# A change to a kernel

A Trainium2 kernel in raw Bass. Each change is traced through the code before it is run; then its result is given, and at the end why.

## The inputs

From the reference program:

~~~python
D_MODEL = 1024
BATCH = 1
SEQ = 256
DEPTH = 1
CHUNK = 64
N_META = 16
Q_BLOCK = 128
ROPE_THETA = 10000.0
NORM_EPS = 1e-6
NEG_INF = -1e30
FOX_HEADS = 8
FOX_HEAD_DIM = 64
DSA_HEADS = 8
Q_RANK = 256
KV_RANK = 128
QK_NOPE_DIM = 64
QK_ROPE_DIM = 32
V_HEAD_DIM = 64
IDX_HEADS = 4
IDX_HEAD_DIM = 64
IDX_ROPE_DIM = 32
IDX_TOPK_MAX = 256
N_EXPERTS = 32
TOP_K = 4
D_EXPERT = D_MODEL
SWIGLU_ALPHA = 1.702
SWIGLU_LIMIT = 7.0
EXPERT_BLOCK = 128
FOX_WIDTH = FOX_HEADS * FOX_HEAD_DIM
DSA_WIDTH = DSA_HEADS * V_HEAD_DIM
IN_SPLITS = (FOX_WIDTH, FOX_WIDTH, FOX_WIDTH, FOX_HEADS, Q_RANK, KV_RANK, QK_ROPE_DIM, IDX_HEAD_DIM, IDX_HEADS, D_MODEL, D_MODEL)
D_IN = sum(IN_SPLITS)
kernel_name = 'hybrid_fox_dsa_moe_meta_layer'
_drawn_inputs = setup_inputs
def setup_inputs(seed: int = 0) -> dict:
    key = jax.random.key(seed)
    ks = jax.random.split(key, 24)
    f32 = jnp.float32
    L = DEPTH
    def nrm(k, shape, scale):
        return jax.random.normal(k, shape, f32) * scale
    def gain(k, shape):
        return 1.0 + 0.02 * jax.random.normal(k, shape, f32)
    return {
        'x': nrm(ks[0], (BATCH, SEQ, D_MODEL), 1.0),
        'meta_tokens': nrm(ks[1], (N_META, D_MODEL), 1.0),
        'norm_mix_g': gain(ks[2], (L, D_MODEL)),
        'w_in': nrm(ks[3], (L, D_MODEL, D_IN), D_MODEL ** -0.5),
        'b_forget': nrm(ks[4], (L, FOX_HEADS), 0.1),
        'q_norm_g': gain(ks[5], (L, Q_RANK)),
        'w_uq': nrm(ks[6], (L, Q_RANK, DSA_HEADS * (QK_NOPE_DIM + QK_ROPE_DIM)), Q_RANK ** -0.5),
        'kv_norm_g': gain(ks[7], (L, KV_RANK)),
        'w_uk': nrm(ks[8], (L, DSA_HEADS, QK_NOPE_DIM, KV_RANK), KV_RANK ** -0.5),
        'w_uv': nrm(ks[9], (L, DSA_HEADS, KV_RANK, V_HEAD_DIM), KV_RANK ** -0.5),
        'w_qidx': nrm(ks[10], (L, Q_RANK, IDX_HEADS * IDX_HEAD_DIM), Q_RANK ** -0.5),
        'kidx_ln_g': gain(ks[11], (L, IDX_HEAD_DIM)),
        'kidx_ln_b': nrm(ks[12], (L, IDX_HEAD_DIM), 0.02),
        'w_branch_a': nrm(ks[13], (L, FOX_WIDTH, D_MODEL), FOX_WIDTH ** -0.5),
        'w_branch_b': nrm(ks[14], (L, DSA_WIDTH, D_MODEL), DSA_WIDTH ** -0.5),
        'w_out': nrm(ks[15], (L, D_MODEL, D_MODEL), D_MODEL ** -0.5),
        'norm_ffn_g': gain(ks[16], (L, D_MODEL)),
        'w_router': nrm(ks[17], (L, D_MODEL, N_EXPERTS), D_MODEL ** -0.5),
        'b_router': nrm(ks[18], (L, N_EXPERTS), 0.01),
        'w_gate_up': nrm(ks[19], (L, N_EXPERTS, D_MODEL, 2 * D_EXPERT), D_MODEL ** -0.5),
        'b_gate_up': nrm(ks[20], (L, N_EXPERTS, 2 * D_EXPERT), 0.01),
        'w_down': nrm(ks[21], (L, N_EXPERTS, D_EXPERT, D_MODEL), D_EXPERT ** -0.5),
        'b_down': nrm(ks[22], (L, N_EXPERTS, D_MODEL), 0.01),
        'norm_final_g': gain(ks[23], (D_MODEL,)),
    }
def setup_inputs(seed=0):
    import zlib
    import numpy as np
    out = dict(_drawn_inputs(seed))
    spreads = {}
    factors = {'kv_norm_g': 3.241, 'b_gate_up': 8.0, 'b_down': 8.0, 'norm_final_g': 2.904}
    for name, (base, spread) in spreads.items():
        noise = np.random.default_rng([zlib.crc32(name.encode()), seed]).standard_normal(out[name].shape)
        drawn = base * np.exp(spread * noise) if base else spread * noise
        out[name] = jnp.asarray(drawn.astype(out[name].dtype))
    for name, factor in factors.items():
        out[name] = (out[name] * factor).astype(out[name].dtype)
    return out
~~~

## The kernel

This version passes the check below. Parts that the changes do not touch are left out, as marked.

~~~python
import concourse.bass as bass
from concourse import mybir
from contextlib import ExitStack
P = 128
D = 1024
SEQ = 256
META = 16
KEYS = META + SEQ
CH = D // P
HEADS = 8
HD = 64
NOPE, ROPE = 64, 32
# ... lines 13 to 16 left out
EXPERTS, TOPK = 32, 4
ARENA = 32352
CAP = 64
PAIRS = EXPERTS // 2
RCOLS = EXPERTS + 2
# ... lines 22 to 24 left out
TAKEN = -3e38
C_QA, C_KA, C_VA, C_MID = 0, 512, 1024, 1536
MID = 8 + QRANK + KVRANK + ROPE + ID + IH
# ... lines 28 to 33 left out
K_ID, K_LT, K_ONE, K_FM, K_CM, K_IOTA, K_COS, K_SIN = 0, 128, 256, 384, 656, 928, 992, 1040
K_THR = 1088
KCOLS = 1092
SLOT = 2048
NSLOT = 8
MIX_LOADS = 24
GU_ROWS = 4
DN_ROWS = 2 * GU_ROWS
EWIDTH = GU_ROWS * 2 * D
ESLOT = 2 * NSLOT * SLOT // EWIDTH
GU_LOADS = CH // GU_ROWS
EXPERT_LOADS = GU_LOADS + 1
PASS_LOADS = EXPERTS * EXPERT_LOADS
PASS_USES = PASS_LOADS // ESLOT
QUARTERS = 4
QWIDTH = EWIDTH // QUARTERS
UNROLL = 2
TURN_LOADS = 2 * UNROLL * EXPERT_LOADS
TURN_USES = TURN_LOADS // ESLOT
TURNS = PAIRS // UNROLL
KEPT_TURN = 5
PIECE = 512
KEPT_FROM = (1, 2)
KEPT_PIECES = [(GU_ROWS - j) * 2 * D // PIECE for j in KEPT_FROM]
KEPT_BASE = (KEPT_PIECES[1], 0)
# ... lines 59 to 65 stand in the diff
BIAS_TURN = KEPT_TURN + 1
LAST_READ = [("mid", 2)] * 2 + [("ka", 1), ("ka", 3), ("qa", 1), ("qa", 3)] + [("va", 2)] * 2 \
    + [("gate", 2 * m + 1) for m in range(8)] + [("ba", 3)] * 2 + [("bb", 3)] * 2 \
# ... lines 69 to 71 left out
def mixer_jobs():
# ... lines 73 to 99 left out
    jobs += [("hT", 0, 0), ("hT", 0, 1), ("hT", 1, 0), ("hT", 1, 1)]
    return jobs
# ... lines 102 to 108 stand in the diff
          norm_final_g, consts, out):
    f32, i32 = mybir.dt.float32, mybir.dt.int32
# ... lines 111 to 116 stand in the diff
        def sb(name, cols, dt=f32):
            return ctx.enter_context(nc.sbuf_tensor(name, [P, cols], dt))
        def sem(name):
            return ctx.enter_context(nc.semaphore(name))
# ... lines 121 to 124 left out
        biasT = sb("biasT", 16 * EXPERTS)
        wr = sb("wr", CH * EXPERTS)
        bfor = sb("bfor", HEADS)
        brt = sb("brt", EXPERTS)
        st = sb("st", 64)
        rk = sb("rk", 8 * EXPERTS)
        gates = sb("gates", 2 * EXPERTS)
# ... lines 132 to 136 left out
        at = [0]
        def take(n):
            at[0] += n
            assert at[0] <= ARENA, at[0]
# ... lines 141 to 166 left out
        at[0] = tail = 15936
# ... lines 168 to 180 left out
        assert at[0] - tail >= NSLOT * SLOT
        more = arena[:, tail:tail + NSLOT * SLOT]
# ... lines 183 to 193 left out
        gain = pr[0:GU_LOADS, 0:GU_ROWS * P]
# ... lines 195 to 201 left out
        at[0] = 0
        hs = take(2 * D).rearrange("p (t n) -> p t n", t=2)
# ... lines 204 to 210 stand in the diff
            take(PIECE)
        small = at[0]
# ... lines 213 to 216 left out
        gz = take(2 * EXPERTS).rearrange("p (t e) -> p t e", t=2)
# ... lines 218 to 222 left out
        at_merged = min(n for n, a in enumerate(kept_at) if a >= merged_end)
        assert at[0] <= tail and kept_at[at_freed] <= freed and kept_at[at_freed + 1] < merged_end
        assert at_merged >= KEPT_BASE[0]
        bdn = arena[0:EXPERTS, kept_at[at_merged]:kept_at[at_merged] + D]
        pickgT = wr[:]
        fold = rk[:, 160:192]
        parts = [biasT[:, t * P:(t + 1) * P] for t in range(2)]
# ... lines 230 to 235 stand in the diff
        gfin = more[:, 3 * D:4 * D]
        ident = kst[:, K_ID:K_ID + P]
# ... lines 238 to 245 left out
        psum = ctx.enter_context(nc.psum_tensor("psum", [P, 8 * 512], f32))
        bank = [psum[:, n * 512:(n + 1) * 512] for n in range(8)]
        def banks(a, b):
            return psum[:, a * 512:b * 512]
        s_x = [sem(f"x_tile{t}_loaded") for t in range(3)]
# ... lines 251 to 255 left out
        s_bias = sem("biases_loaded")
        s_mixw = sem("small_mixer_weights_loaded")
        s_btf = sem("biases_transposed")
        s_bT = sem("biases_in_sbuf")
        s_late = sem("late_vectors_loaded")
        s_wr = sem("router_loaded")
        s_gfin = sem("final_gain_loaded")
# ... lines 263 to 270 stand in the diff
                          for n in range(ESLOT) for q in range(QUARTERS - 1)}
        s_eighth = sem("first_eighth_of_first_slot_used")
        s_seventh = sem("seventh_eighth_of_last_load_loaded")
        filled = [sem(f"bank{n}_filled") for n in range(ROT)]
        emptied = [sem(f"bank{n}_emptied") for n in range(ROT)]
# ... lines 276 to 310 left out
        s_rp = sem("router_partial_sums_ready")
        s_rc = sem("router_partial_sums_in_sbuf")
# ... lines 313 to 320 stand in the diff
        s_mask = sem("router_mask_ready")
        s_np = sem("pass_count_ready")
# ... lines 323 to 339 left out
        s_low = sem("features_of_even_expert_out_of_psum")
# ... lines 341 to 358 left out
        def job_bank(name):
            return bank[JOB[name] % ROT]
        def fill_begin(pe, name):
            n = JOB[name]
            if n >= ROT:
                pe.wait_ge(emptied[n % ROT], n // ROT)
        def fill_end(last, name):
            last.then_inc(filled[JOB[name] % ROT], 1)
        def wait_filled(eng, name):
            eng.wait_ge(filled[JOB[name] % ROT], JOB[name] // ROT + 1)
        def empty_end(last, name):
            last.then_inc(emptied[JOB[name] % ROT], 1)
        def wait_emptied(eng, name):
            eng.wait_ge(emptied[JOB[name] % ROT], JOB[name] // ROT + 1)
        def slot_done(eng, tb, o):
            idx = GU_LOADS + o
            eng.wait_ge(wide_used[idx % ESLOT], tb * (QUARTERS * TURN_USES) + QUARTERS * (idx // ESLOT + 1))
        def cols(first, n):
            return slice(first, first + n) if isinstance(first, int) else bass.ds(first, n)
        def strided(row, c, j):
            return row.rearrange("q (b p j) -> q b j p", p=P, j=j)[:, c // j, c % j, :]
        def slot(n):
            return ring[:, (n % NSLOT) * SLOT:(n % NSLOT + 1) * SLOT]
        def eslot(k):
            home, n = divmod(k % ESLOT, ESLOT // 2)
            return (ring if home else more)[:, n * EWIDTH:(n + 1) * EWIDTH]
# ... lines 385 to 398 left out
        def _(sp):
            sp.dma_start(h1[:, 0:D], x[0, 0:P, :]).then_inc(s_x[0], 16)
            sp.dma_start(kst[:, 0:P], consts[:, 0:P]).then_inc(s_idn, 16)
            first = slot(0)[:, 0:CH * (MID // 2)].rearrange("p (c n) -> p c n", c=CH)
            half = CH // 2
            sp.dma_start(first[:, 0:half, :], w_in_v[:, 0:half, C_MID:C_MID + MID // 2]).then_inc(s_first, 16)
            sp.dma_start(h1[:, D:2 * D], x[0, P:2 * P, :]).then_inc(s_x[1], 16)
            sp.dma_start(first[:, half:CH, :], w_in_v[:, half:CH, C_MID:C_MID + MID // 2]).then_inc(slot_loaded[0], 16)
# ... lines 407 to 424 left out
            def gate_up_rows(e, part):
                r = part * GU_ROWS * P
                return w_gu[0, cols(e, 1), r:r + GU_ROWS * P, :].rearrange("e (p j) n -> p (e j n)", j=GU_ROWS)
            def down_rows(e):
                return w_dn[0, cols(e, 1), :, :].rearrange("e (p j) n -> p (e j n)", j=DN_ROWS)
            def rows_of(idx_less, e0):
                m, part = divmod(idx_less, EXPERT_LOADS)
                return gate_up_rows(e0 + m, part) if part < GU_LOADS else down_rows(e0 + m - 1)
            def slot_free(idx, base):
                sp.wait_ge(wide_used[idx % ESLOT], base + QUARTERS * (idx // ESLOT))
            def part_of(idx, rows, q0, q1, arrived):
                part = slice(q0 * QWIDTH, q1 * QWIDTH)
                sp.dma_start(eslot(idx)[:, part], rows[:, part]).then_inc(arrived, 16)
            def whole_load(idx, base, e0):
# ... lines 439 to 447 stand in the diff
                            sp.wait_ge(s_eighth, passes + 1)
# ... lines 449 to 460 stand in the diff
                    whole = wide_loaded[idx % ESLOT]
                    slot_free(idx, base)
                    rows = rows_of(idx - GU_LOADS, 1) if left else down_rows(EXPERTS - 1)
                    if left >= HALVES:
                        part_of(idx, rows, 0, QUARTERS, whole)
                    elif left >= ESLOT:
                        part_of(idx, rows, 0, 2, half_loaded[left])
                        part_of(idx, rows, 2, QUARTERS, whole)
                    elif left:
                        for q in range(QUARTERS):
                            part_of(idx, rows, q, q + 1, whole if q == QUARTERS - 1 else quarter_loaded[left, q])
                    else:
                        for q in range(QUARTERS - 1):
                            part_of(idx, rows, q, q + 1, quarter_loaded[left, q])
                        sp.dma_start(eslot(idx)[:, 6 * D:7 * D], rows[:, 6 * D:7 * D]).then_inc(s_seventh, 16)
                        sp.dma_start(eslot(idx)[:, 7 * D:8 * D], rows[:, 7 * D:8 * D]).then_inc(whole, 16)
            def loops_of_loads(b, base, first, last):
                with sp.Fori(first, last) as j:
                    turn = j * (QUARTERS * TURN_USES) + base
                    if not isinstance(b, int):
                        turn = sp.snap(turn)
                    for o in range(TURN_LOADS):
                        whole_load(REFILL_END + o, turn, j * (2 * UNROLL) + 1)
            def whole_pass(b):
                base = b * (QUARTERS * PASS_USES)
                if not isinstance(b, int):
                    base = sp.snap(base)
                first_refill(base, b)
                kept_turn = (KEPT_LOAD[0] - REFILL_END) // TURN_LOADS
                assert (KEPT_LOAD[1] - REFILL_END) // TURN_LOADS == kept_turn
                loops_of_loads(b, base, 0, kept_turn)
                for idx in range(REFILL_END + kept_turn * TURN_LOADS, REFILL_END + (kept_turn + 1) * TURN_LOADS):
                    if idx in KEPT_LOAD:
                        slot_free(idx, base)
                        part_of(idx, rows_of(idx - GU_LOADS, 1), 0, KEPT_FROM[KEPT_LOAD.index(idx)],
                                wide_loaded[idx % ESLOT])
                        continue
                    whole_load(idx, base, 1)
                    if idx == KEPT_LOAD[0] + ESLOT:
                        sp.dma_start(bdn, b_dn[0]).then_inc(s_bdn, 16)
                loops_of_loads(b, base, kept_turn + 1, LOAD_TURNS)
                last_loads(base)
            def mixer_slots_free(first, last):
                for n in range(first, last):
                    job = LAST_READ[MIX_LOADS - NSLOT + n]
                    if job is None:
# ... lines 507 to 509 left out
            def last_slot_ahead():
                rows = gate_up_rows(1, 1)
                part_of(3, rows, 0, 2, s_ahead)
                yield
                part_of(3, rows, 2, 3, s_ahead)
# ... lines 515 to 527 stand in the diff
            sp.dma_start(eslot(2), gate_up_rows(1, 0)).then_inc(wide_loaded[2], 16)
            sp.wait_ge(s_mg, 4)
            kept_pieces(at_merged, sum(KEPT_PIECES), 0)
            ahead = last_slot_ahead()
            mixer_slots_free(4, 6)
            next(ahead)
            sp.wait_ge(s_three, 1)
            next(ahead)
            mixer_slots_free(7, 8)
# ... lines 537 to 554 stand in the diff
                    for n in range(at_freed, at_merged):
                        kept_pieces(n, n + 1, 0)
                    whole_pass(b)
            sp.wait_ge(wide_used[0], n_pass * (QUARTERS * PASS_USES))
            sp.dma_start(gfin, norm_final_g.rearrange("(a n) -> a n", a=1).broadcast_to([P, D])).then_inc(s_gfin, 16)
            for n, col in enumerate(OUT_COLS):
# ... lines 561 to 564 left out
        def _(pool):
# ... lines 566 to 580 left out
            pool.dma_start(wr[:].rearrange("p (b n) -> p b n", b=GU_LOADS),
                           w_router[0].rearrange("(b p j) e -> p b (j e)", p=P, j=GU_ROWS)).then_inc(s_wr, 16)
# ... lines 583 to 591 left out
        def _(sc):
            vector_rows(sc, norm_mix_g, V_MIX, CH, s_vec)
            sc.dma_start(gain,
                         norm_ffn_g.rearrange("a (c n) -> (a c) n", c=GU_LOADS)).then_inc(s_vec, 16)
            sc.wait_ge(s_clear, 1)
            sc.activation(st[:, 60:61], st[:, 61:62], ACT.Sqrt)
            for t, (rows, _) in enumerate(TILES):
# ... lines 599 to 603 left out
            def copy_out(name, dst, src):
                wait_filled(sc, name)
                empty_end(sc.activation(dst, src, ACT.Copy), name)
# ... lines 607 to 683 left out
            def output_tile(n):
                sc.wait_ge(s_pv, 2 * n + 2)
                dst = (oaT if n < 2 else obT)[:, 2 * (n % 2):2 * (n % 2) + 2, :]
                sc.activation(dst, bank[6 + n % 2].rearrange("p (c k) -> p c k", c=2), ACT.Copy).then_inc(s_on, 1)
            for i, (b, t, h) in enumerate(ITEMS):
# ... lines 689 to 704 left out
            for t in range(2):
# ... lines 706 to 712 left out
                sc.activation(hs[:, t, :].rearrange("q (b j p) -> q b j p", p=P, j=GU_ROWS),
                              h1[:, t * D:(t + 1) * D].rearrange("q (b p j) -> q b j p", p=P, j=GU_ROWS),
                              ACT.Copy, scale=st[:, 22 + t:23 + t]).then_inc(s_hs, 1)
            for t in range(2):
# ... lines 717 to 722 stand in the diff
                slot_done(sc, tb, o)
                if read is not None:
                    sc.wait_ge(s_act, read)
                sc.activation(gl.rearrange("q (b j p) -> q b j p", p=P, j=DN_ROWS),
                              banks(home, home + 2).rearrange("q (b p j) -> q b j p", p=P, j=DN_ROWS),
                              ACT.Copy).then_inc(s_gl, 1)
# ... lines 729 to 731 left out
            def pick_out(x, home, dst=pickgT):
                sc.wait_ge(s_pgf, x + 1)
                sc.activation(dst[0:CAP, :], bank[home][0:CAP, 0:2 * P], ACT.Copy)
                sc.activation(dst[CAP:2 * CAP, :], bank[home][0:CAP, 0:2 * P], ACT.Copy).then_inc(s_pgt, 1)
            def down_out(tb, o, home):
                slot_done(sc, tb, o)
                sc.activation(yr, bank[home], ACT.Copy).then_inc(s_y, 1)
            def expert_pair(tb, u, last):
# ... lines 740 to 751 left out
                rows_out(tb, o + 4, 2, a + 2)
                pick_out(a + 1, 7)
# ... lines 754 to 767 stand in the diff
                    for u in range(UNROLL):
                        expert_pair(tb, u, False)
                sc.wait_ge(s_gzf, b + 1)
                sc.activation(gT, bank[1][0:EXPERTS, 0:2 * P], ACT.Copy).then_inc(s_gT, 1)
                with sc.Fori(BIAS_TURN, TURNS - 1) as j:
                    tb = sc.snap(b * TURNS + j)
                    for u in range(UNROLL):
                        expert_pair(tb, u, False)
                tb = sc.snap(b * TURNS + (TURNS - 1))
# ... lines 777 to 779 left out
            for t in range(2):
                sc.wait_ge(s_acc[t], n_pass * EXPERTS)
# ... lines 782 to 788 left out
            for n, col in enumerate(OUT_COLS):
                sc.activation(fin[:, 1, col], fin[:, 1, col], ACT.Copy, scale=st[:, 31:32]).then_inc(s_fin1, 1)
# ... lines 791 to 793 left out
        def _(dve):
            v = nc.vector
            chain = [0]
            def link(ins):
                chain[0] += 1
                ins.then_inc(s_dch, 1)
                dve.wait_ge(s_dch, chain[0])
            def scaled(dst, src, vec, cols):
                return v.tensor_tensor(dst, src, vec.unsqueeze(2).broadcast_to([P] + cols), ALU.mult)
            def rope4(dst1, dst2, x1, x2, c, s, tmp):
# ... lines 804 to 807 left out
                link(v.tensor_tensor(d_, x2, c, ALU.mult))
                v.tensor_tensor(dst1, a, b_, ALU.subtract)
                return v.tensor_tensor(dst2, c_, d_, ALU.add)
            def input_scale(t):
# ... lines 812 to 819 left out
                link(ins)
# ... lines 821 to 832 left out
            def scaled_features(t):
# ... lines 834 to 836 left out
                v.tensor_tensor(xnT[:, :, col:col + rows], xr[:, :, t * P:(t + 1) * P],
                                bank[7 - t][:, 0:P].unsqueeze(1).broadcast_to([P, CH, P]), ALU.mult).then_inc(s_xn, 1)
# ... lines 839 to 890 left out
            v.tensor_tensor(lte, ltri, ident, ALU.add).then_inc(s_lte, 1)
# ... lines 892 to 924 left out
            for t in range(2):
                w = WIDTH[t]
                for h in range(IH):
                    n = t * IH + h
                    wait_emptied(dve, ("dots", t, h))
                    base = cmask[:, KEYS - w:KEYS] if h == 0 else isc[:, t, 0:w]
# ... lines 931 to 941 left out
            for i in range(len(ITEMS) + 2):
# ... lines 943 to 950 left out
                    ins = v.tensor_tensor_reduce(out=sm[:, i % 3, 0:w], in0=job_bank(("S", i))[:, 0:w],
                                                 in1=mask, scale=-scale, scalar=3e38, op0=ALU.add,
                                                 op1=ALU.min, accum_out=st[:, 16 + i % 3:17 + i % 3])
# ... lines 954 to 963 left out
                if i >= 2:
                    k = i - 2
                    _, t, h = ITEMS[k]
# ... lines 967 to 1004 left out
            def gathered_first(n):
                dve.wait_ge(s_gath, n * 2 + 1)
                for k in range(2):
                    scaled(xg[:, 2 * k:2 * k + 2, :], bank[0][:, 256 * k:256 * (k + 1)].rearrange("p (c j) -> p c j", c=2),
                           vT[:, V_FFN + 2 * k:V_FFN + 2 * k + 2], [2, P]).then_inc(s_xg if k else s_xg0, 1)
            def gathered(n, first=0):
                for k in range(first, 2):
                    dve.wait_ge(s_gath, n * 2 + (k + 1))
                    scaled(xg[:, 4 * k:4 * k + 4, :], bank[k].rearrange("p (c j) -> p c j", c=4),
# ... lines 1014 to 1023 left out
            def features_out(t, n):
                name = ("hT", t, n)
                wait_filled(dve, name)
                src = job_bank(name).rearrange("p (c k) -> p c k", c=4)
                empty_end(scaled(hT[:, 4 * n:4 * n + 4, t * P:(t + 1) * P], src,
# ... lines 1029 to 1036 left out
            def partial_sums_out(t):
                dve.wait_ge(s_rp, t + 1)
                v.tensor_copy(parts[t], bank[7 - t][:, 256:256 + P]).then_inc(s_rc, 1)
            def choose(t):
                dve.wait_ge(s_rt, t + 1)
                link(v.scalar_tensor_tensor(lg[:, t, :], bank[7 - t][:, 0:EXPERTS], st[:, 22 + t:23 + t],
                                            brt[:], ALU.mult, ALU.add))
                link(v.max(st[:, 40:48], lg[:, t, :]))
                link(v.match_replace(wk[:, 32 * t:32 * t + 32], st[:, 36:44], lg[:, t, :], TAKEN))
# ... lines 1046 to 1049 left out
            def rank_tile(t):
                dve.wait_ge(s_rank, t + 1)
                v.scalar_tensor_tensor(rk3[:, t, 0:EXPERTS], bank[7][:, 64 + 32 * t:96 + 32 * t], RANK0,
                                       msk[:, 32 * t:32 * t + 32], ALU.add, ALU.mult).then_inc(s_rkt, 1)
                dve.wait_ge(s_rkt, t + 1)
# ... lines 1055 to 1062 stand in the diff
            add_projected(1, 0)
            features_out(0, 1)
            row_scale(0)
# ... lines 1066 to 1069 left out
            rank_tile(0)
            features_out(1, 1)
            row_scale(1)
# ... lines 1073 to 1079 stand in the diff
            v.tensor_copy(npi[:], st[:, 49:50]).then_inc(s_np, 1)
            dve.wait_ge(s_np, 1)
            n_pass = dve.value_load(npi[0:1, 0:1], min_val=1, max_val=SEQ // CAP)
            bias = biasT[:].rearrange("p (m e) -> p m e", e=EXPERTS)
            STEPS, FIRST_STEPS = 3, 1 + 4 + 4
            TURN_STEPS = 2 * UNROLL * STEPS
            PASS_STEPS = FIRST_STEPS + (EXPERTS - 1) * STEPS + 1
            def gate_weights(mlink, b):
                dve.wait_ge(s_rex, 2)
                mlink(v.tensor_tensor(ex, ex, msk, ALU.mult))
                mlink(v.tensor_reduce(st[:, 26:28], ex.rearrange("p (t e) -> p t e", t=2), AX.X, ALU.add))
# ... lines 1091 to 1097 stand in the diff
                def mlink(ins):
                    step[0] += 1
                    ins.then_inc(s_moe, 1)
                    dve.wait_ge(s_moe, first + step[0])
# ... lines 1102 to 1111 left out
            def clamped(mlink, x, e, home, read=None, count=None, glu=glu):
                rows = banks(home, home + 2).rearrange("p (m j) -> p m j", m=8)
# ... lines 1114 to 1118 left out
                if read is None:
# ... lines 1120 to 1123 left out
                if read is not None:
                    dve.wait_ge(read, count)
# ... lines 1126 to 1130 left out
            def add_rows(x):
                for t in range(2):
                    dve.wait_ge(s_sc, x * 2 + (t + 1))
                    half = h1[:, t * D:(t + 1) * D]
                    v.tensor_tensor(half, half, banks(4 + 2 * t, 6 + 2 * t), ALU.add).then_inc(s_acc[t], 1)
                for t in range(2):
                    dve.wait_ge(s_acc[t], x + 1)
            def add_last_rows(x, b):
                for t in range(2):
                    for n in range(2):
# ... lines 1141 to 1144 left out
                        part = h1[:, t * D + n * 512:t * D + (n + 1) * 512]
                        ins = v.tensor_tensor(part, part, bank[4 + 2 * t + n], ALU.add)
# ... lines 1147 to 1168 left out
            with dve.Fori(0, n_pass) as b:
# ... lines 1170 to 1172 left out
                v.memset(st[:, 51:52], 0.0).then_inc(s_low, 1)
# ... lines 1174 to 1183 left out
                for t in range(2):
                    dve.wait_ge(s_bm, b * 2 + (t + 1))
                    half = h1[:, t * D:(t + 1) * D]
                    v.tensor_tensor(half, half, banks(4 + 2 * t, 6 + 2 * t), ALU.add).then_inc(s_ba[t], 1)
# ... lines 1188 to 1211 left out
        def _(pe):
            mm = nc.tensor.matmul
            tr = nc.tensor.transpose
            def loaded(n):
                pe.wait_ge(slot_loaded[n % NSLOT], 16 * (n // NSLOT + 1))
            def used(last, n):
                last.then_inc(wide_used[n % ESLOT], 1)
# ... lines 1219 to 1505 left out
            def project(t, n, c0, c1):
# ... lines 1507 to 1509 left out
                for c in range(c0, c1):
# ... lines 1511 to 1514 left out
                    ins = mm(job_bank(name), gaS[:, c, t * P:(t + 1) * P], w[:, n * 512:(n + 1) * 512],
# ... lines 1516 to 1519 left out
            def residual_features(t, n):
                name = ("hT", t, n)
                fill_begin(pe, name)
                wait_emptied(pe, ("out", t, n))
                for c in range(4):
                    ins = tr(job_bank(name)[:, c * P:(c + 1) * P],
                             strided(h1[:, t * D:(t + 1) * D], 4 * n + c, GU_ROWS), ident)
                fill_end(ins, name)
            def route(t, n):
                wait_emptied(pe, ("hT", t, n))
                wrv = wr[:].rearrange("p (c e) -> p c e", c=CH)
                for g in range(4):
                    c = 4 * n + g
                    ins = mm(bank[7 - t][32 * g:32 * g + EXPERTS, 256:256 + P], wrv[:, c, :],
                             hT[:, c, t * P:(t + 1) * P], start=n == 0, stop=n == 1)
                if n == 1:
                    ins.then_inc(s_rp, 1)
            def route_sum(t):
                pe.wait_ge(s_fold, 1)
                pe.wait_ge(s_rc, t + 1)
                mm(bank[7 - t][:, 0:EXPERTS], parts[t], fold, start=True, stop=True).then_inc(s_rt, 1)
            def gather(k):
                for c in range(4):
                    for t in range(2):
                        ins = mm(bank[k][:, c * P:(c + 1) * P], hs[:, t, (4 * k + c) * P:(4 * k + c + 1) * P],
                                 pick[:, t, :], start=t == 0, stop=t == 1)
                ins.then_inc(s_gath, 1)
            def gather_first(t, k, c0=0, c1=4):
                for c in range(c0, c1):
                    ins = mm(bank[k][:, c * P:(c + 1) * P], hs[:, t, (4 * k + c) * P:(4 * k + c + 1) * P],
# ... lines 1550 to 1565 left out
            route(0, 0)
            route(0, 1)
# ... lines 1568 to 1594 stand in the diff
            wait_emptied(pe, last_jobs[0])
# ... lines 1596 to 1612 stand in the diff
                wait_emptied(pe, last_jobs[n])
            def features(x, home):
                pe.wait_ge(s_gl, x + 1)
                for m in range(CH):
                    ins = tr(bank[home + m // 4][:, (m % 4) * P:(m % 4 + 1) * P], gl[:, m * P:(m + 1) * P], ident)
                ins.then_inc(s_tf, 1)
            def arrived(tb, o):
# ... lines 1620 to 1626 stand in the diff
                pe.wait_ge(half_loaded[left], ahead[0])
            def gate_up(tb, o, e, home, fresh, between, before_end, kept=None, ending=False,
                        first_pass_rows=None):
                for c in range(CH):
                    k, j = divmod(c, GU_ROWS)
                    if c == 0 and first_pass_rows is not None:
                        pe.wait_ge(s_xg0, first_pass_rows)
                    elif c == (2 if first_pass_rows is not None else 0) or c == 4:
                        if fresh is not None:
                            pe.wait_ge(s_xg, fresh + (c // 4 + 1))
                    if ending and j == 0:
                        first_half(o + k)
                    if j == (GU_ROWS // 2 if ending else 0):
                        arrived(tb, o + k)
                        if o + k == GU_LOADS - 1 and e == 1:
                            pe.wait_ge(s_ahead, ahead[1])
                    if c == CH - 1:
# ... lines 1644 to 1649 stand in the diff
                    for n in range(2):
                        for h in range(2):
                            part = w[:, h * D + n * 512:h * D + (n + 1) * 512]
# ... lines 1653 to 1658 stand in the diff
                            ins.then_inc(s_eighth, 1)
                    used(ins, idx)
                    if c == 1 and first_pass_rows is not None:
                        gather_first(1, 1)
                    if c == 3 and between is not None:
                        between()
            def pick_rows(x, e, home=7):
                for t in range(2):
                    ins = tr(bank[home][0:CAP, t * P:(t + 1) * P], pickg[:, e, t, :], ident)
                ins.then_inc(s_pgf, 1)
            def down_chunk(c, w, first, last, home=1, rows=glu):
                for n in range(2):
                    ins = mm(bank[home][n * CAP:(n + 1) * CAP, :], rows[:, c * CAP:(c + 1) * CAP],
                             w[:, n * 512:(n + 1) * 512], start=first, stop=last)
                return ins
            def down(tb, o, x, ending=False):
# ... lines 1675 to 1679 left out
                idx = GU_LOADS + o
                for c in range(CH):
                    if ending and c == CH // 2:
                        arrived(tb, o)
                    ins = down_chunk(c, eslot(idx)[:, c * D:(c + 1) * D], c == 0, c == CH - 1)
                    if c % 2 == 1:
                        used(ins, idx)
            def scatter(x, picked=pickgT, each_bank=False):
                pe.wait_ge(s_pgt, x + 1)
                pe.wait_ge(s_y, x + 1)
                for t in range(2):
                    for n in range(2):
                        ins = mm(bank[4 + 2 * t + n], picked[n * CAP:(n + 1) * CAP, t * P:(t + 1) * P],
                                 yr[n * CAP:(n + 1) * CAP, :], start=True, stop=True)
# ... lines 1694 to 1696 left out
            ahead, passes, kept_loads = [None, None], [None], [None]
            def expert_pair(tb, u, ending=False, kept=None):
# ... lines 1699 to 1709 left out
                pe.wait_ge(s_low, g + 1)
# ... lines 1711 to 1723 left out
            def end_part(idx, c, parts, b):
                left, q = PASS_LOADS - 1 - idx, c * QUARTERS // parts
                if c * QUARTERS % parts:
                    if left == 0 and c == CH - 1:
                        pe.wait_ge(wide_loaded[idx % ESLOT], b * (16 * PASS_USES) + 16 * PASS_USES)
                elif left == 0 and q == QUARTERS - 1:
                    pe.wait_ge(s_seventh, ahead[0])
                elif q < QUARTERS - 1:
                    pe.wait_ge(quarter_loaded[left, q], ahead[0])
                else:
                    pe.wait_ge(wide_loaded[idx % ESLOT], b * (16 * PASS_USES) + 16 * PASS_USES)
            def end_down(idx, b, c0, c1, home, rows):
                for c in range(c0, c1):
                    end_part(idx, c, CH, b)
                    ins = down_chunk(c, eslot(idx)[:, c * D:(c + 1) * D], c == 0, c == CH - 1, home, rows)
                    if c % 2 == 1:
                        used(ins, idx)
            def last_pair(tb, b):
# ... lines 1742 to 1744 left out
                first = PASS_LOADS - ESLOT
                pe.wait_ge(s_low, g + 1)
                for c in range(CH):
                    k, j = divmod(c, GU_ROWS)
                    idx = first + k
                    end_part(idx, j, GU_ROWS, b)
                    if c == CH - 1:
                        pe.wait_ge(s_pkg, g + 1)
                    for n in range(2):
                        for h in range(2):
                            ins = mm(bank[2 + n][h * CAP:(h + 1) * CAP, :], xg[:, c, CAP:2 * CAP],
                                     eslot(idx)[:, (2 * j + h) * D + n * 512:(2 * j + h) * D + (n + 1) * 512],
# ... lines 1757 to 1762 left out
                end_down(first + 2, b, 0, CH, 1, glu)
                pe.wait_ge(s_act, x + 2)
                end_down(first + 3, b, 0, CH // 4, 0, glu_end)
                pe.wait_ge(s_lin, g + 1)
                scatter(x)
                end_down(first + 3, b, CH // 4, CH, 0, glu_end)
# ... lines 1769 to 1773 left out
                gather_first(0, 1)
            with pe.Fori(0, n_pass) as b:
# ... lines 1776 to 1789 stand in the diff
                    for u in range(UNROLL):
                        expert_pair(tb, u)
                passes[0] = None
                tb = pe.snap(b * TURNS + KEPT_TURN)
                for u in range(UNROLL):
                    expert_pair(tb, u, False, u)
                for t in range(2):
                    ins = tr(bank[1][0:EXPERTS, t * P:(t + 1) * P], gz[:, t, :], ident)
                ins.then_inc(s_gzf, 1)
                pe.wait_ge(s_bdn, ahead[0])
# ... lines 1800 to 1802 left out
                for t in range(2):
                    for n in range(2):
                        ins = mm(bank[4 + 2 * t + n], gT[:, t * P:(t + 1) * P], bdn[:, n * 512:(n + 1) * 512],
                                 start=True, stop=True)
                    ins.then_inc(s_bm, 1)
                with pe.Fori(BIAS_TURN, TURNS - 1) as j:
                    tb = pe.snap(b * TURNS + j)
                    for u in range(UNROLL):
                        expert_pair(tb, u)
                tb = pe.snap(b * TURNS + (TURNS - 1))
                expert_pair(tb, 0, True)
                last_pair(tb, b)
                for t in range(2):
                    pe.wait_ge(s_acc[t], x + EXPERTS)
# ... lines 1817 to 1820 left out
def _constants(np):
# ... lines 1822 to 1832 left out
    for t, (rows, col) in enumerate(TILES):
# ... lines 1834 to 1859 left out
~~~

## The check

Each version is built for the chip and then run in the instruction-level simulator with its race detector on. The run must end, and the outputs must be finite and agree with the reference within bounds. A version can fail by a data race, a semaphore race, a deadlock, NaN or inf, wrong values, a read of memory that it has not written, or a refusal by the build. The simulator fills memory that was never written with NaN and refuses most reads of bytes that still belong to an earlier tile. The race detector takes semaphore waits and drains, with what follows from them, as order. Queue order serves between TensorE's matmuls and transposes, except in the row-tile case below; on another engine it does not order a compute instruction's write after an earlier compute instruction's read, whatever the distance. It also counts as data races, when nothing orders them, two engines on one PSUM bank and 32-partition quadrant, reads included; two matmuls from different row tiles of one tiling mode into one bank and quadrant; and two Pool instructions in which different Q7 cores both read or both write the same 16 partitions, the cores being counted from each operand's start partition. A wait on an engine's compute instruction covers its earlier compute instructions. Most reads of SBUF or PSUM bytes last written under another tensor's name are refused, padding included.

## Change 1, to the kernel above

~~~diff
--- before.py
+++ after.py
@@ -59,7 +59,8 @@
 KEPT_LOADS = 5
 KEPT_EXPERT = 2 * UNROLL * KEPT_TURN + 1
 REFILL_END = 3 * ESLOT
-REFILL_PARTS = (QUARTERS, 2, 2)
+REFILL_ENDS = ((1, 2, 3, 4), (2, 3), (1, 2, 4), (4,), (4,), (2, 4), (2, 4), (4,))
+HELD_ROW = CH - 1
 HALVES = TURN_LOADS - GU_LOADS
 LOAD_TURNS = (PASS_LOADS - ESLOT - REFILL_END) // TURN_LOADS
 KEPT_LOAD = [GU_LOADS + EXPERT_LOADS * (KEPT_EXPERT + 2 * u - 1) + 1 for u in range(UNROLL)]
@@ -102,7 +103,7 @@
 def attention_items():
     return [(b, t, 2 * pair + u) for b in range(2) for pair in range(HEADS // 2) for u in range(2) for t in range(2)]
 WARM_UP = 2
-WARM_GAP = 2
+BIAS_GAPS = (9, 7, 7, 9)
 ROT = 6
 def build(nc, x, meta, w_in, b_forget, w_uq, w_uk, w_uv, w_qidx, kln_g, kln_b, w_a, w_b, w_out,
           norm_mix_g, norm_ffn_g, q_norm_g, kv_norm_g, w_router, b_router, w_gu, b_gu, w_dn, b_dn,
@@ -111,6 +112,7 @@
     ALU, ACT, AX = mybir.AluOpType, mybir.ActivationFunctionType, mybir.AxisListType
     JOBS = mixer_jobs()
     JOB = {name: n for n, name in enumerate(JOBS)}
+    BIAS_BANK = JOB[("out", 1, 0)] % ROT
     ITEMS = attention_items()
     ctx = ExitStack()
     with ctx:
@@ -204,7 +206,7 @@
         hT = take(2 * D)
         gl, glu, lin = hT[:, 0:D], hT[:, D:D + 512], hT[:, D + 512:2 * D]
         sg = gl[:, 0:512]
-        braw = [hT[32 * n:32 * n + EXPERTS, D:2 * D] for n in (1, 2)]
+        held = hT[:, 0:2 * D]
         hT = hT.rearrange("p (c k) -> p c k", c=CH)
         early = at[0]
         while at[0] < freed:
@@ -230,6 +232,7 @@
         glu_end, pickgT_end = squares[:, 0:512], squares[:, 512:512 + 2 * P]
         gT = kst[0:EXPERTS, K_LT:K_LT + 2 * P]
         yr = kst[:, K_FM:K_FM + 512]
+        braw = [yr[32 * n:32 * n + EXPERTS, :] for n in range(4)]
         OUT_COLS = (slice(0, 256), slice(256, D))
         fin = more[:, 0:2 * D].rearrange("p (t n) -> p t n", t=2)
         spare = more[:, 2 * D:3 * D]
@@ -263,8 +266,11 @@
         slot_loaded = [sem(f"slot{n}_loaded") for n in range(NSLOT)]
         wide_loaded = [sem(f"wide_slot{n}_loaded") for n in range(ESLOT)]
         wide_used = [sem(f"wide_slot{n}_used") for n in range(ESLOT)]
-        part_loaded = [sem(f"first_parts_of_slot{n}_loaded") for n in range(len(REFILL_PARTS))]
+        part_loaded = {n: sem(f"first_parts_of_refill{n}_loaded")
+                       for n, ends in enumerate(REFILL_ENDS) if len(ends) > 1}
         s_kept = sem("kept_gate_up_rows_loaded")
+        s_held = sem("last_rows_of_first_expert_loaded")
+        s_early = sem("last_quarter_of_first_rows_of_third_expert_loaded")
         s_ahead = sem("first_half_of_last_slot_loaded")
         half_loaded = {n: sem(f"first_half_of_load{n}_before_the_end_loaded") for n in range(ESLOT, HALVES)}
         quarter_loaded = {(n, q): sem(f"quarter{q}_of_load{n}_before_the_end_loaded")
@@ -313,8 +319,6 @@
         s_fold = sem("four_identities_side_by_side_ready")
         s_rt = sem("router_products_ready")
         s_rank = sem("ranks_counted")
-        s_count = sem("rows_of_all_experts_counted")
-        s_top = sem("places_above_the_largest_logits_ready")
         s_rkt = sem("rank_table_ready")
         s_rmx = sem("router_maximum_ready")
         s_rex = sem("router_exp_ready")
@@ -439,9 +443,9 @@
                 slot_free(idx, base)
                 sp.dma_start(eslot(idx), rows_of(idx - GU_LOADS, e0)).then_inc(wide_loaded[idx % ESLOT], 16)
             def first_refill(base, passes):
-                for n, parts in enumerate(REFILL_PARTS):
-                    idx, per = ESLOT + n, QUARTERS // parts
-                    for q in range(per, QUARTERS + 1, per):
+                for n, ends in enumerate(REFILL_ENDS):
+                    idx, done = ESLOT + n, 0
+                    for q in ends:
                         if n == 0 and q == 1:
                             dst, src = (a[:, 0:QWIDTH].rearrange("p (h n) -> p h n", h=2)
                                         for a in (eslot(idx), rows_of(idx - GU_LOADS, 1)))
@@ -449,12 +453,12 @@
                             sp.dma_start(dst[:, :, 0:512], src[:, :, 0:512]).then_inc(part_loaded[0], 16)
                             sp.wait_ge(wide_used[0], base + 1)
                             sp.dma_start(dst[:, :, 512:D], src[:, :, 512:D]).then_inc(part_loaded[0], 16)
-                            continue
-                        sp.wait_ge(wide_used[n], base + q)
-                        part_of(idx, rows_of(idx - GU_LOADS, 1), q - per, q,
-                                wide_loaded[n] if q == QUARTERS else part_loaded[n])
-                for idx in range(ESLOT + len(REFILL_PARTS), REFILL_END):
-                    whole_load(idx, base, 1)
+                        else:
+                            sp.wait_ge(wide_used[idx % ESLOT], base + QUARTERS * (idx // ESLOT - 1) + q)
+                            part_of(idx, rows_of(idx - GU_LOADS, 1), done, q,
+                                    wide_loaded[idx % ESLOT] if q == ends[-1] else part_loaded[n])
+                        done = q
+                assert ESLOT + len(REFILL_ENDS) == REFILL_END
             def last_loads(base):
                 for idx in range(REFILL_END + LOAD_TURNS * TURN_LOADS, PASS_LOADS):
                     left = PASS_LOADS - 1 - idx
@@ -515,13 +519,24 @@
                 yield
                 part_of(3, rows, 3, QUARTERS, wide_loaded[3])
                 yield
+            def first_rows():
+                sp.dma_start(eslot(0), gate_up_rows(0, 0)).then_inc(wide_loaded[0], 16)
+                yield
+                part_of(1, gate_up_rows(0, 1), 0, 3, wide_loaded[1])
+                part_of(1, gate_up_rows(2, 0), 3, QUARTERS, s_early)
+                yield
+            def held_row():
+                rows = gate_up_rows(0, 1)
+                sp.dma_start(held, rows[:, 3 * QWIDTH:QUARTERS * QWIDTH]).then_inc(s_held, 16)
             def kept_pieces(n0, n1, u):
                 col = KEPT_FROM[u] * 2 * D + PIECE * (n0 - KEPT_BASE[u])
                 sp.dma_start(arena[:, kept_at[n0]:kept_at[n0] + PIECE * (n1 - n0)],
                              gate_up_rows(KEPT_EXPERT + 2 * u, 1)[:, col:col + PIECE * (n1 - n0)]).then_inc(s_kept, 16)
             sp.wait_ge(s_pv, len(ITEMS) // 4)
-            for idx in range(2):
-                sp.dma_start(eslot(idx), gate_up_rows(0, idx)).then_inc(wide_loaded[idx], 16)
+            for n in range(4):
+                sp.dma_start(braw[n], b_gu[0, :, n * 512:(n + 1) * 512]).then_inc(s_bias, 16)
+            for _ in first_rows():
+                pass
             kept_pieces(0, KEPT_BASE[0], 1)
             kept_pieces(KEPT_BASE[0], at_freed, 0)
             mixer_slots_free(0, 4)
@@ -537,18 +552,24 @@
             next(ahead)
             for n in range(at_freed, at_merged):
                 kept_pieces(n, n + 1, 0)
+            sp.wait_ge(s_rp, 2)
+            held_row()
             whole_pass(0)
             sp.wait_ge(s_np, 1)
             n_pass = sp.value_load(npi[0:1, 0:1], min_val=1, max_val=SEQ // CAP)
             with sp.If(n_pass > 1):
                 with sp.Fori(1, n_pass) as b:
+                    first = first_rows()
                     for idx in range(ESLOT):
                         sp.wait_ge(wide_used[idx], b * (QUARTERS * PASS_USES))
-                        if idx < 3:
-                            sp.dma_start(eslot(idx), gate_up_rows(idx // 2, idx % 2)).then_inc(wide_loaded[idx], 16)
+                        if idx < 2:
+                            next(first)
+                        elif idx == 2:
+                            sp.dma_start(eslot(2), gate_up_rows(1, 0)).then_inc(wide_loaded[2], 16)
                         else:
                             for _ in last_slot_ahead():
                                 pass
+                    held_row()
                     kept_pieces(0, KEPT_BASE[0], 1)
                     kept_pieces(KEPT_BASE[0], at_freed, 0)
                     kept_pieces(at_merged, sum(KEPT_PIECES), 0)
@@ -717,6 +738,8 @@
                 sc.wait_ge(s_rmx, t + 1)
                 sc.activation(rk[:, 64 + 32 * t:96 + 32 * t], rk[:, 32 * t:32 * t + 32], ACT.Exp,
                               bias=st[:, 24 + t:25 + t]).then_inc(s_rex, 1)
+            sc.wait_ge(s_btf, 1)
+            sc.activation(biasT[:], bank[BIAS_BANK], ACT.Copy).then_inc(s_bT, 1)
             sc.wait_ge(s_np, 1)
             n_pass = sc.value_load(npi[0:1, 0:1], min_val=1, max_val=SEQ // CAP)
             def rows_out(tb, o, home, read=None):
@@ -754,14 +777,7 @@
                 down_out(tb, o + 5, 1)
                 sigmoid(a + 2)
             with sc.Fori(0, n_pass) as b:
-                sc.wait_ge(s_low, b * PAIRS + 1)
-                for n in range(2):
-                    sc.dma_start(braw[n], b_gu[0, :, n * D:(n + 1) * D]).then_inc(s_bias, 16)
                 rows_out(sc.snap(b * TURNS), -1, 6)
-                sc.wait_ge(s_btf, b + 1)
-                sc.activation(biasT[:].rearrange("p (h n) -> p h n", h=2),
-                              banks(0, 2).rearrange("p (h n) -> p h n", h=2)[:, :, 0:CH * EXPERTS],
-                              ACT.Copy).then_inc(s_bT, 1)
                 sigmoid(b * EXPERTS)
                 with sc.Fori(0, BIAS_TURN) as j:
                     tb = sc.snap(b * TURNS + j)
@@ -1055,8 +1071,7 @@
                 pick_tile(t, slice(0, 2)).then_inc(s_pick0, 1)
             v.tensor_reduce(fold, ident.rearrange("p (g e) -> p e g", g=P // EXPERTS), AX.X,
                             ALU.add).then_inc(s_fold, 1)
-            v.memset(st[:, 36:40], 3e38).then_inc(s_top, 1)
-            dve.wait_ge(s_top, 1)
+            link(v.memset(st[:, 36:40], 3e38))
             add_projected(0, 0)
             add_projected(0, 1)
             features_out(0, 0)
@@ -1073,7 +1088,7 @@
             partial_sums_out(1)
             choose(1)
             rank_tile(1)
-            dve.wait_ge(s_count, 1)
+            dve.wait_ge(s_rank, 3)
             link(v.tensor_reduce(st[:, 48:49], bank[6][:, 128:160], AX.X, ALU.max))
             link(v.tensor_tensor(st[:, 52:56], thr, st[:, 48:49].broadcast_to([P, SEQ // CAP]), ALU.is_lt))
             link(v.tensor_reduce(st[:, 49:50], st[:, 52:56], AX.X, ALU.add))
@@ -1091,7 +1106,7 @@
                 mlink(v.reciprocal(st[:, 26:28], st[:, 26:28]))
                 mlink(v.tensor_tensor(gt3, ex.rearrange("p (t e) -> p t e", t=2),
                                       st[:, 26:28].unsqueeze(2).broadcast_to([P, 2, EXPERTS]), ALU.mult))
-                dve.wait_ge(s_bT, b + 1)
+                dve.wait_ge(s_bT, 1)
                 v.tensor_scalar(gz, gt3, st[:, 50:51], None, ALU.mult)
             def expert_steps(first):
                 step = [0]
@@ -1568,27 +1583,31 @@
             residual_features(1, 0)
             route_sum(0)
             project(1, 1, 6, 8)
-            def bias_features():
-                for m in range(2 * CH):
-                    h, c = divmod(m, CH)
-                    part = slice(32 * (h + 1), 32 * (h + 1) + EXPERTS)
-                    ins = tr(bank[h][:, c * EXPERTS:(c + 1) * EXPERTS], strided(braw[h], c, DN_ROWS),
-                             ident[part, part])
-                ins.then_inc(s_btf, 1)
+            bias_parts = [(n // 2, n % 2, c) for c in range(DN_ROWS) for n in (0, 2, 1, 3)]
+            bias_done = [0]
+            def bias_features(count):
+                if bias_done[0] == 0:
+                    pe.wait_ge(s_bias, 64)
+                for h, q, c in bias_parts[bias_done[0]:bias_done[0] + count]:
+                    part = slice(32 * (2 * h + q), 32 * (2 * h + q) + EXPERTS)
+                    m = h * CH + c
+                    ins = mm(bank[BIAS_BANK][64 * q:64 * (q + 1), m * EXPERTS:(m + 1) * EXPERTS],
+                             braw[2 * h + q].rearrange("e (p j) -> e j p", j=DN_ROWS)[:, c, :], ident[part, part],
+                             start=True, stop=True)
+                bias_done[0] += count
+                if bias_done[0] == len(bias_parts):
+                    ins.then_inc(s_btf, 1)
             last_jobs = {JOB[name] % ROT: name for name in JOBS[-ROT:]}
             pe.wait_ge(s_mask, 1)
             mk = [rk[:, 192 + 32 * t:224 + 32 * t] for t in range(2)]
             rb = bank[7]
             mm(rb[:, 64:96], ltri, mk[0], start=True, stop=True)
             mm(rb[:, 96:128], ones, mk[0], start=True, stop=False).then_inc(s_rank, 1)
-            def stay_warm(n):
-                for _ in range(n):
-                    mm(bank[1][:, 0:P], ident, ident, start=True, stop=True)
-            wait_emptied(pe, last_jobs[1])
-            stay_warm(WARM_GAP)
+            wait_emptied(pe, ("out", 1, 0))
+            bias_features(BIAS_GAPS[0])
             residual_features(1, 1)
             route(1, 0)
-            stay_warm(WARM_GAP)
+            bias_features(BIAS_GAPS[1])
             route(1, 1)
             pe.wait_ge(s_pick0, 1)
             pe.wait_ge(s_hs, 1)
@@ -1596,17 +1615,18 @@
             gather_first(0, 0, 0, 2)
             route_sum(1)
             gather_first(0, 0, 2, 4)
-            stay_warm(WARM_GAP)
+            bias_features(BIAS_GAPS[2])
             pe.wait_ge(s_mask, 2)
             mm(rb[:, 96:128], ltri, mk[1], start=False, stop=True).then_inc(s_rank, 1)
             for t in range(2):
                 ins = mm(bank[6][:, 128:160], ones, mk[t], start=t == 0, stop=t == 1)
-            ins.then_inc(s_count, 1)
+            ins.then_inc(s_rank, 1)
             gather_first(0, 1, 0, 2)
             pe.wait_ge(s_pick0, 2)
             pe.wait_ge(s_hs, 2)
             gather_first(1, 0)
             gather_first(0, 1, 2, 4)
+            bias_features(BIAS_GAPS[3])
             pe.wait_ge(s_np, 1)
             n_pass = pe.value_load(npi[0:1, 0:1], min_val=1, max_val=SEQ // CAP)
             for n in range(2, ROT):
@@ -1620,7 +1640,7 @@
                 idx = GU_LOADS + o
                 pe.wait_ge(wide_loaded[idx % ESLOT], tb * (16 * TURN_USES) + 16 * (idx // ESLOT + 1))
                 n = idx - ESLOT
-                if 0 <= n < len(REFILL_PARTS) and passes[0] is not None:
+                if n in part_loaded and passes[0] is not None:
                     pe.wait_ge(part_loaded[n], passes[0][n])
             def first_half(o):
                 left = PASS_LOADS - 1 - (TURNS - 1) * TURN_LOADS - GU_LOADS - o
@@ -1644,6 +1664,9 @@
                         before_end()
                     idx = GU_LOADS + o + k
                     w = eslot(idx)[:, 2 * j * D:2 * (j + 1) * D]
+                    if o + k == GU_LOADS + 1 and e == 0 and j == GU_ROWS - 1:
+                        pe.wait_ge(s_early, ahead[0])
+                    is_held = first_pass_rows is not None and c == HELD_ROW
                     is_kept = kept is not None and k == 1 and j >= KEPT_FROM[kept]
                     if is_kept and kept == 0 and j == KEPT_FROM[0]:
                         pe.wait_ge(s_kept, kept_loads[0])
@@ -1653,6 +1676,8 @@
                             if is_kept:
                                 piece = kept_at[KEPT_BASE[kept] + (j - KEPT_FROM[kept]) * 4 + 2 * h + n]
                                 part = arena[:, piece:piece + PIECE]
+                            elif is_held:
+                                part = held[:, h * D + n * 512:h * D + (n + 1) * 512]
                             ins = mm(bank[home + n][h * CAP:(h + 1) * CAP, :], xg[:, c, e * CAP:(e + 1) * CAP],
                                      part, start=c == 0, stop=c == CH - 1)
                         if c == n == 0 and first_pass_rows is not None:
@@ -1776,14 +1801,14 @@
                 x = pe.snap(b * EXPERTS)
                 ahead[0] = pe.snap(b * 16 + 16)
                 ahead[1] = pe.snap(b * 32 + 32)
-                arrivals = (QUARTERS, 1, 1)
-                passes[0] = [pe.snap(b * (16 * n) + 16 * n) for n in arrivals]
-                def biases_loaded():
-                    pe.wait_ge(s_bias, b * 32 + 32)
+                arrivals = [len(ends) - 1 + (n == 0) for n, ends in enumerate(REFILL_ENDS)]
+                passes[0] = [pe.snap(b * (16 * n) + 16 * n) if n else None for n in arrivals]
+                def held_row_loaded():
+                    pe.wait_ge(s_held, ahead[0])
                 kept_loads[0] = pe.snap(b * (16 * KEPT_LOADS) + 16 * KEPT_LOADS)
-                gate_up(pe.snap(b * TURNS), -GU_LOADS, 0, 6, x, None, biases_loaded,
+                gate_up(pe.snap(b * TURNS), -GU_LOADS, 0, 6, x, None, held_row_loaded,
                         first_pass_rows=pe.snap(b + 1))
-                bias_features()
+                pe.wait_ge(s_bT, 1)
                 features(x, 4)
                 with pe.Fori(0, KEPT_TURN) as j:
                     tb = pe.snap(b * TURNS + j)
~~~

### Trace

1. Hunks, in order.
- Constants: `REFILL_ENDS` replaces `REFILL_PARTS`; `HELD_ROW` = 7; `BIAS_GAPS` sums to 32; `BIAS_BANK` is new.
- Buffers: `held` = `hT[:, 0:2*D]`, the bytes of `gl`, `glu`, `lin`. `braw` becomes four 32-partition strips of `yr` in `kst`.
- Semaphores: `part_loaded` is a dict over n = 0, 1, 2, 5, 6; `s_held`, `s_early` are new; `s_count`, `s_top` go.
- SP: `first_refill` covers loads 4 to 11 in parts; `first_rows`, `held_row`; the bias DMAs move to SP behind `s_pv`.
- ScalarE: the `biasT` copy leaves the pass loop; the `s_low` wait and two DMAs go.
- VectorE: `link` on the memset; `s_rank` 3; `s_bT` 1.
- TensorE: `bias_features` becomes 32 matmuls into `bank[BIAS_BANK]` in place of `stay_warm`; new waits in `gate_up`; `s_bT` before `features(x, 4)`.

2. Constants. `EWIDTH` = 8192, `ESLOT` = 4, `GU_LOADS` = 2, `QWIDTH` = 2048, `REFILL_END` = 12, and the assert 4 + 8 == 12 holds. Semaphores: two removed, four added; the total cannot be formed from the printed lines. `JOBS` ends with four `hT` jobs. `last_jobs` takes `JOBS[-6:]`, and the new `pe.wait_ge(s_bT, 1)` stands before `features(x, 4)`, which writes banks 4 and 5. The lines that fix `BIAS_BANK` are left out; it lies in 0 to 5.

3. Partial refill of slot 1. Load 1 now holds quarters 0 to 2 of `gate_up_rows(0, 1)`, and quarter 3 holds `gate_up_rows(2, 0)`. Load 4 is `rows_of(2, 1)` = `down_rows(0)`; load 5 is `rows_of(3, 1)` = `gate_up_rows(2, 0)`. With ends (2, 3), load 5 writes quarters 0 to 1 after `wide_used[1]` ≥ 2 and quarter 2 after ≥ 3. Chunks c = 4, 5, 6 give those increments. Chunk 7 reads `held` and still calls `used`, so the count stays 4 per use. `wide_loaded[1]` gets 16 per use as before. The reader of quarter 3 waits: `o + k == GU_LOADS + 1` gives idx 5, `j == 3`, `pe.wait_ge(s_early, ahead[0])`. The data path is consistent.

4. `arrivals` = [4, 1, 2, 0, 0, 1, 1, 0]. For n = 0 the increments of `part_loaded[0]` are two for q = 1, then q = 2 and q = 3: four. n = 2 has q = 1, 2: two. n = 5 and 6 have one each. The wait value for idx 9 is base + 4·(2−1) + q; the old `slot_free` gave base + 8, which q = 4 reproduces. These counts agree.

5. `held_row` against readers of `hT`. `sp.wait_ge(s_rp, 2)` follows `route(1, 1)`, the last printed TensorE reader of `hT`; those matmuls waited on `wait_emptied(pe, ("hT", t, n))`, which covers the VectorE writes. TensorE waits on `s_held` in `before_end` at c = 7. `rows_out(..., -1, 6)` overwrites `gl` only after `slot_done`, idx 1, `wide_used[1]` ≥ 4, which chunk 7 posts. In later passes `held_row()` follows the waits on all four `wide_used`; slot 3's last use comes behind `s_act` x + 2 and `s_lin`. The first pass is closed by `s_rp` and `slot_done`.

6. `braw` over `kst[:, K_FM:K_FM+512]`, columns 384 to 895, the two masks. SP writes after `s_pv` ≥ 32 // 4 = 8. `output_tile(n)` waits for 2n + 2 with n up to 3, so 8 is the final count and all score masking is behind it. The bytes keep the name `kst`. `down_out` rewrites `yr` after later TensorE increments. This access is ordered.

7. `s_rank`. The increments are 1, 2, 3, all from TensorE in program order. VectorE waits 1, 2, 3. No ambiguity arises. `link` on the memset adds one to `chain` consistently.

8. Values of the bias matmuls. `braw[2h+q]` holds columns (2h+q)·512 onward; with "e (p j) -> e j p", j = 8, p = 64, lhsT is [32, 64] and rhs is [32, 32]. The output row 64q + p, column block m = 8h + c, equals bias[e, h·1024 + (64q+p)·8 + c]. That matches `strided(..., DN_ROWS)` of the old form, and `biasT` column m·32 + e matches the old copy. Does anything overwrite `biasT` afterwards? `parts` aliases it; `route_sum(1)` reads `parts[1]` before the last bias matmul, and the copy waits on `s_btf`. The values are right if the writes are ordered.

9. Row tiles of the bias matmuls. The operands start at partition 32·(2h+q): `part = slice(32 * (2 * h + q), ...)`, K = 32. The Trainium skill, "TensorE: Matmul & The Clock Gate", states that the row tile follows the operands' start partition and the column tile follows the output's, at 0/32/64/96, so the starts are legal by that page. Running `bias_parts` for c = 0, with n in (0, 2, 1, 3):
- n = 0: h = 0, q = 0, row tile 0, output partitions 0 to 63, columns 0 to 31.
- n = 2: h = 1, q = 0, row tile 64, output partitions 0 to 63, columns 256 to 287.
- n = 1: h = 0, q = 1, row tile 32, output partitions 64 to 127, columns 0 to 31.
- n = 3: h = 1, q = 1, row tile 96, output partitions 64 to 127, columns 256 to 287.

Do the first two conflict? Both write `bank[BIAS_BANK]`, quadrants 0 and 1, with the same tile shape (K = 32, M = 64), from row tiles 0 and 64. The loop contains no wait and no increment between them; the only wait is `pe.wait_ge(s_bias, 64)` before the first. The Trainium skill, "PSUM — Partial Sum Buffer", states that two TensorE writes from different row tiles of one tiling mode into one bank and quadrant collide, that software must synchronise them, and that different addresses in the bank do not help. The check counts this as a data race, and queue order does not serve across row tiles. The removed version sent h = 0 to `bank[0]` and h = 1 to `bank[1]`, one row tile per bank. The pair repeats for every c up to 7, and the last trip (c = 7, rows 32 and 96) has it too.

10. Build legality. `BIAS_GAPS[3]` brings `bias_done` to 32, so `ins` is defined when `s_btf` is posted. All operands are fp32, lhsT and rhs lie in SBUF on the same partitions, the output is in PSUM within one bank. The ScalarE copy is [128, 512] on both sides. Nothing printed breaks a stated operand rule.

11. Remaining places. `wait_emptied(pe, last_jobs[1])` went with `stay_warm`; `gather_first(0, 1, ...)` writes bank 1, and whether `route`'s waits cover it depends on the left-out job order. For deadlock: ScalarE waits on `s_btf` before `s_np`; TensorE posts `s_btf` after `s_hs` 2 and `s_mask` 2, which ScalarE and VectorE supply earlier. No cycle appears.

12. Weighing. The semaphore counts close, and the data layout closes. The conflict of step 9 lies in the first two matmuls of `bias_features(BIAS_GAPS[0])`, holds on every schedule, and comes before the expert loop. It ranks above the possible bank 1 hazard of step 11. The forecast is a data race: two row tiles writing one PSUM bank and quadrant without a semaphore between them.

Verdict before the run: it fails with a data race (chance of passing: 7 in 100).

### Result

The version failed with a data race.

~~~text
PsumBankConflict: PSUM bank conflict (core 0): PE WRITE(psum) and the earlier PE WRITE(psum) both use PSUM bank 3, partitions 0-31, and nothing orders them: the earlier instruction is PE instruction #676 and engine PE is only synchronized with PE instructions through #671. PSUM collision: two Tensor Engine matmuls from different row tiles (stationary operands at SBUF partitions 0 and 64, tiling mode 32x64) write the same PSUM bank quadrant (partitions 0-63 and 0-63) without ordering. The PE array runs different row tiles of one tiling mode concurrently; on trn2 this is NRT error 1004 (PSUM_COLLISION) at 4 or more fp32 columns per matmul and silently wrong sums at 1-2 columns.
Prior Instruction I-3763 :  PE Matmult wait:S[biases_loaded]>=64 out=[dt.float32@psum_set+1536:[[4096, 64], [1, 32]]] in=[dt.float32@kst_set:[[1092, 32], [1, 32]], dt.float32@kst_set+384:[[1092, 32], [8, 64]]] start_tensor_calc=True stop_tensor_calc=True tile_size=(32, 64) tile_position=(0, 0) 
Current Instruction I-3764 :  PE Matmult out=[dt.float32@psum_set+1792:[[4096, 64], [1, 32]]] in=[dt.float32@kst_set+69952:[[1092, 32], [1, 32]], dt.float32@kst_set+70272:[[1092, 32], [8, 64]]] start_tensor_calc=True stop_tensor_calc=True tile_size=(32, 64) tile_position=(64, 0) 
~~~

## Trying a fix

Step 9 found this fault. I-3763 and I-3764 are its n = 0 and n = 2 matmuls, into bank 3 at columns 0 and 256; I-3763's only wait is `biases_loaded`. A repair must order h = 1 after h = 0; rows 0 and 32 keep separate quadrants.

~~~diff
--- before.py
+++ after.py
@@ -739,5 +739,5 @@
                 sc.activation(rk[:, 64 + 32 * t:96 + 32 * t], rk[:, 32 * t:32 * t + 32], ACT.Exp,
                               bias=st[:, 24 + t:25 + t]).then_inc(s_rex, 1)
-            sc.wait_ge(s_btf, 1)
+            sc.wait_ge(s_btf, 2)
             sc.activation(biasT[:], bank[BIAS_BANK], ACT.Copy).then_inc(s_bT, 1)
             sc.wait_ge(s_np, 1)
@@ -1584,9 +1584,13 @@
             route_sum(0)
             project(1, 1, 6, 8)
-            bias_parts = [(n // 2, n % 2, c) for c in range(DN_ROWS) for n in (0, 2, 1, 3)]
+            bias_parts = [(h, q, c) for h in range(2) for c in range(DN_ROWS) for q in range(2)]
+            bias_half = len(bias_parts) // 2
+            assert BIAS_GAPS[0] + BIAS_GAPS[1] == bias_half
             bias_done = [0]
             def bias_features(count):
                 if bias_done[0] == 0:
                     pe.wait_ge(s_bias, 64)
+                if bias_done[0] == bias_half:
+                    pe.wait_ge(s_btf, 1)
                 for h, q, c in bias_parts[bias_done[0]:bias_done[0] + count]:
                     part = slice(32 * (2 * h + q), 32 * (2 * h + q) + EXPERTS)
@@ -1596,5 +1600,5 @@
                              start=True, stop=True)
                 bias_done[0] += count
-                if bias_done[0] == len(bias_parts):
+                if bias_done[0] % bias_half == 0:
                     ins.then_inc(s_btf, 1)
             last_jobs = {JOB[name] % ROT: name for name in JOBS[-ROT:]}
~~~

`BIAS_GAPS` reaches 16 after its second call, so the two halves split at a call boundary. Row tiles 0 and 32 write quadrants 0-1 and 2-3; tiles 64 and 96 follow the wait on `s_btf`. ScalarE waits for 2, the final count, and TensorE's wait for 1 precedes the second increment. No semaphore is added. The remaining risk is a fault that the early stop hid, in the refill parts or `held`, or one resting on left-out lines. Chance of passing: 80 in 100.

The patched version passed the check.

The run confirms that grouping `bias_parts` by h, with one wait between the halves, clears the reported conflict; the patched version was not run on a chip. The patch cures the fault: an engine-posted increment on `s_btf` orders every h = 1 matmul after the h = 0 ones. It gives up overlap between the halves, while the shared bank stays. The try's word "must" was too strong: with h = 0 and h = 1 in separate banks, as before the change, the collision would not arise either. The refill, `held` and `s_rank` hunks passed only together with the rest. The printed code shows no other place to mend.

## Why change 1 failed

The deciding rule is in the message and in the Trainium skill, "PSUM — Partial Sum Buffer": row tiles of one tiling mode may not write one bank and quadrant unsynchronised, even at disjoint columns. At 32 columns per matmul a chip would be harmed too, with error 1004. Before the change, h = 0 went to `bank[0]` and h = 1 to `bank[1]`, one row tile for each bank.

The trace in hindsight. Step 9 decided it, and holds. The message settles `BIAS_BANK`, left open in step 2, as 3. The bank 1 doubt of step 11 is settled for the checker: the patched version does not restore `wait_emptied(pe, last_jobs[1])` in the bias block and passes.

Several steps rested on left-out lines. Step 5 did for the readers of `gl`, `glu` and `lin` before the later `held_row()`. Step 6 did for the increments of `s_pv` and the readers of the masks. Steps 7 and 11 did for `chain`, `s_mask` and the job order.

To carry over. When a change packs matmuls with fewer than 128 contraction rows into one PSUM bank, list each one's operand start partition, bank and output quadrants. Two with different start partitions and the same tile shape that share a bank and quadrant need a semaphore wait or an explicit drain between them, separate banks or quadrants, or a single row tile.
